# A change to a kernel

A Trainium2 kernel in Tile. Each change is traced through the code before it is run; then its result is given, and at the end why.

## The inputs

From the reference program:

~~~python
D_MODEL = 1024
BATCH = 1
SEQ = 1024
DEPTH = 1
N_ATTN_HEADS = 8
ATTN_HEAD_DIM = 64
ATTN_WIDTH = N_ATTN_HEADS * ATTN_HEAD_DIM
N_REC_HEADS = 4
REC_HEAD_DIM = 128
REC_WIDTH = N_REC_HEADS * REC_HEAD_DIM
D_MIX = ATTN_WIDTH + REC_WIDTH
IN_COLS = 3 * ATTN_WIDTH + N_ATTN_HEADS + 4 * REC_WIDTH
SPLIT_POINTS = (ATTN_WIDTH, 2 * ATTN_WIDTH, 3 * ATTN_WIDTH,
                3 * ATTN_WIDTH + N_ATTN_HEADS,
                3 * ATTN_WIDTH + N_ATTN_HEADS + REC_WIDTH,
                3 * ATTN_WIDTH + N_ATTN_HEADS + 2 * REC_WIDTH,
                3 * ATTN_WIDTH + N_ATTN_HEADS + 3 * REC_WIDTH)
D_FF = 2816
CONV_WIDTH = 3
FOX_BLOCK = 128
HGRN_CHUNK = 64
LN_EPS = 1e-5
RMS_EPS = 1e-6
DEEPNORM_ALPHA = (2.0 * DEPTH) ** 0.25
DEEPNORM_BETA = (8.0 * DEPTH) ** -0.25
kernel_name = 'hybrid_fox_hgrn2_deepnorm'
_drawn_inputs = setup_inputs
def setup_inputs(seed: int = 0) -> dict:
    key = jax.random.key(seed)
    ks = jax.random.split(key, 17)
    def nrm(k, shape, scale):
        return jax.random.normal(k, shape, jnp.float32) * scale
    col_scale = jnp.concatenate([
        jnp.ones((2 * ATTN_WIDTH,), jnp.float32),
        jnp.full((ATTN_WIDTH,), DEEPNORM_BETA, jnp.float32),
        jnp.ones((N_ATTN_HEADS + 2 * REC_WIDTH,), jnp.float32),
        jnp.full((REC_WIDTH,), DEEPNORM_BETA, jnp.float32),
        jnp.ones((REC_WIDTH,), jnp.float32)])
    return {
        'x': nrm(ks[0], (BATCH, SEQ, D_MODEL), 1.0),
        'ln_emb_g': 1.0 + nrm(ks[1], (D_MODEL,), 0.05),
        'ln_emb_b': nrm(ks[2], (D_MODEL,), 0.02),
        'w_in': nrm(ks[3], (DEPTH, D_MODEL, IN_COLS), D_MODEL ** -0.5) * col_scale,
        'fox_f_bias': 1.0 + nrm(ks[4], (DEPTH, N_ATTN_HEADS), 0.1),
        'fox_norm_g': 1.0 + nrm(ks[5], (DEPTH, ATTN_WIDTH), 0.05),
        'hgrn_lower_bounds': nrm(ks[6], (DEPTH, REC_WIDTH), 0.1),
        'hgrn_norm_g': 1.0 + nrm(ks[7], (DEPTH, REC_WIDTH), 0.05),
        'w_o': nrm(ks[8], (DEPTH, D_MIX, D_MODEL), D_MIX ** -0.5 * DEEPNORM_BETA),
        'ln_mix_g': 1.0 + nrm(ks[9], (DEPTH, D_MODEL), 0.05),
        'ln_mix_b': nrm(ks[10], (DEPTH, D_MODEL), 0.02),
        'w_up': nrm(ks[11], (DEPTH, D_MODEL, 2 * D_FF), D_MODEL ** -0.5 * DEEPNORM_BETA),
        'conv_w': nrm(ks[12], (DEPTH, CONV_WIDTH, 2 * D_FF), CONV_WIDTH ** -0.5),
        'conv_b': nrm(ks[13], (DEPTH, 2 * D_FF), 0.02),
        'w_down': nrm(ks[14], (DEPTH, D_FF, D_MODEL), D_FF ** -0.5 * DEEPNORM_BETA),
        'ln_ffn_g': 1.0 + nrm(ks[15], (DEPTH, D_MODEL), 0.05),
        'ln_ffn_b': nrm(ks[16], (DEPTH, D_MODEL), 0.02),
    }
def setup_inputs(seed=0):
    import zlib
    import numpy as np
    out = dict(_drawn_inputs(seed))
    spreads = {}
    factors = {'fox_f_bias': 3.291,
     'fox_norm_g': 3.367,
     'hgrn_norm_g': 5.851,
     'ln_mix_b': 2.9,
     'conv_b': 8.0,
     'ln_ffn_b': 2.86}
    for name, (base, spread) in spreads.items():
        noise = np.random.default_rng([zlib.crc32(name.encode()), seed]).standard_normal(out[name].shape)
        drawn = base * np.exp(spread * noise) if base else spread * noise
        out[name] = __import__('jax').numpy.asarray(drawn.astype(out[name].dtype))
    for name, factor in factors.items():
        out[name] = (out[name] * factor).astype(out[name].dtype)
    return out
~~~

## The kernel

This version passes the check below. Parts that the changes do not touch are left out, as marked.

~~~python
import math
from contextlib import ExitStack
import numpy as np
import concourse.bass as bass
import concourse.tile as tile
from concourse import mybir
F32 = mybir.dt.float32
F32R = mybir.dt.float32r
BF16 = mybir.dt.bfloat16
U8 = mybir.dt.uint8
AF = mybir.ActivationFunctionType
ALU = mybir.AluOpType
AX = mybir.AxisListType
PSUM = bass.MemoryType.PSUM
P = 128
S = 1024
D = 1024
NT = S // P
KT = D // P
# ... lines 20 to 27 left out
KH = KT // 2
ALPHA = 2.0 ** 0.25
# ... lines 30 to 41 left out
LNT = ""
LNX = ('M', 'PS', 'P', 'P')
LNXP = (2, 3)
# ... lines 45 to 65 left out
XK = 8
LNO = ''
# ... lines 68 to 77 left out
XT = 1
# ... lines 79 to 92 left out
KORD = [4, 5, 6, 7, 0, 1, 2, 3]
# ... lines 94 to 99 left out
C_ID, C_ONE, C_BD, C_TRI, C_OH, C_RST = 0, 128, 256, 384, 512, 513
# ... lines 101 to 109 left out
def body(tc, x, rows, fbias, pp, wi, wt, wo, wup, wdn, cst, msk, out):
    nc = tc.nc
    mm = nc.tensor.matmul
    act = nc.scalar.activation
    tt = nc.vector.tensor_tensor
    ts = nc.vector.tensor_scalar
    stt = nc.vector.scalar_tensor_tensor
    def f(ap):
        return ap.bitcast(F32)
    top = ExitStack()
    with top:
        pool = lambda es, name, bufs=1, side="left", **kw: es.enter_context(
            tc.tile_pool(name=name, bufs=bufs, side=side, reuse_waits="tile", **kw))
# ... lines 123 to 126 left out
        a1d = tc.dram_tile([NT, P, D], F32, name="a1d")
        wp = pool(top, "wp", 2, "right")
        cp = pool(top, "cst")
# ... lines 130 to 142 left out
        ident = ct[:, C_ID:C_ID + P]
        ones = ct[:, C_ONE:C_ONE + P]
        bdiag = ct[:, C_BD:C_BD + P]
        rst = cp.tile([P, S], F32, name="rst", tag="rst")
# ... lines 147 to 155 left out
        crow = cp.tile([P, S], F32R, name="crow", tag="crow")
# ... lines 157 to 160 left out
            mraw = wp.tile([P, S], F32, name="wraw", tag="wraw")
# ... lines 162 to 173 left out
        def load_w(src, th="whi", tl="wlo"):
            raw = wp.tile([P, KT, P], F32, name="wraw", tag="wraw")
            nc.sync.dma_start(raw, src.rearrange("p (k c) -> p k c", k=KT))
            hi = wp.tile([P, KT, P], F32R, name="whi", tag=th)
            lo = (cp if tl == "rst" else wp).tile([P, KT, P], F32R, name="wlo", tag=tl)
# ... lines 179 to 198 left out
        last_mm = [None]
# ... lines 200 to 206 left out
        def ln_stats(pl, src, mode=""):
            st = pl.tile([P, 12], F32, name="lnst", tag="lnst", bufs=2)
            nc.vector.bn_stats(st[:, 0:6], src[:, 0:512])
            nc.vector.bn_stats(st[:, 6:12], src[:, 512:1024])
            mv = pl.tile([P, 4], F32, name="lnmv", tag="lnmv", bufs=2)
# ... lines 212 to 214 left out
        def ln_rstd(mv, pe):
            (nc.gpsimd.tensor_scalar if pe else ts)(mv[:, 1:2], mv[:, 1:2], LN_EPS, None, ALU.add)
            nc.gpsimd.tensor_tensor(mv[:, 2:3], mv[:, 1:2], mhalf, ALU.pow)
# ... lines 218 to 229 left out
        def layer_norm(pl, src, dst, g, b, add=tt, mode=None):
            mode = LNO if mode is None else mode
            mv = ln_stats(pl, src, mode)
            if "S" in mode:
                stt(dst, src, mv[:, 0:1], g, ALU.subtract, ALU.mult)
                stt(dst, dst, mv[:, 2:3], b, ALU.mult, ALU.add)
                return
            ln_shift(mv, "M" in mode)
            ln_scale(mv, dst, src, g, "M" in mode)
            add(dst, dst, b, ALU.add)
        def bcast_row(pl, r, name, tag=None):
# ... lines 241 to 257 left out
        with ExitStack() as es:
# ... lines 259 to 275 left out
            def load_wi(ks):
                for k in ks:
                    raw = wr.tile([P, 520], F32, name="wir", tag="wir")
# ... lines 279 to 297 left out
            def norm_T(i):
# ... lines 299 to 301 left out
                if i < NSTT:
                    mv = ln_stats(p2, y, LNT)
# ... lines 304 to 316 left out
            for i in range(NT):
# ... lines 318 to 328 left out
                hk = [(h, k) for h in range(2) for k in range(KT)] if i >= XK else \
# ... lines 330 to 343 left out
        def qk_proj(p, o, getps, rawt=None):
            for nm, src, sca in (("q", wt[p], 0.125), ("k", wt[4 + p], 1.0)):
# ... lines 346 to 348 left out
                for h in range(2):
# ... lines 350 to 352 left out
                    if rawt:
                        raw = rawt(h)
# ... lines 355 to 362 left out
        def v_proj(p, getps, vtile, vstage, getpt, rawt=None):
# ... lines 364 to 372 left out
            for h in range(2):
# ... lines 374 to 382 left out
                if rawt and (RV3 if p == 3 else RV):
                    raw = rawt(h)
# ... lines 385 to 396 left out
        def chain(*gens):
            for g in gens:
                yield from g
        gv = pool(qkp_es, "gv")
# ... lines 401 to 404 left out
        with ExitStack() as es:
# ... lines 406 to 433 left out
            for hf in range(2):
                pc = cyc()
                for j in range(4):
                    nc.tensor.transpose(out=pc[0:NAH, j * P:(j + 1) * P], in_=fa[:, hf * 4 + j, :],
                                        identity=ident)
# ... lines 439 to 501 left out
            def hgrn(h):
# ... lines 503 to 507 left out
                pl = sh.tile([P, S], F32R, name="dpl", tag="s")
# ... lines 509 to 517 left out
                for lv in LEVELS:
# ... lines 519 to 565 left out
                    for hf in range(2):
# ... lines 567 to 585 left out
                        else:
                            m = MASKED.index(lv)
                            later = lambda t: t.rearrange("p c (n h w) -> p c n h w", n=nc_, h=2)[:, :, :, 1, :]
                            if lv > 1:
                                src = later(pdv)
                            else:
                                src = pd[:, hf * 256:(hf + 1) * 256].rearrange("p (c n w) -> p c n w", c=4, w=1)
# ... lines 593 to 609 left out
                for hf in range(2):
                    pd = cyc()
                    for j in range(4):
                        c0 = (hf * 4 + j) * CH
                        nc.tensor.transpose(out=pd[:, j * CH:(j + 1) * CH], in_=kd[:, c0:c0 + CH],
                                            identity=ident)
                    (nc.scalar.copy if KDTE == "scalar" else nc.vector.tensor_copy)(kdT[:, hf * 512:(hf + 1) * 512], pd)
                yield
                st = S_("st")
                for hf in range(2):
# ... lines 620 to 624 left out
                    for j in range(4 if hf == 0 else 3):
                        c = hf * 4 + j
                        dst = st[:, (c + 1) * P:(c + 2) * P]
# ... lines 628 to 635 left out
                for hf in range(2):
                    for j in range(4):
                        c = hf * 4 + j
                        dst = po_[hf][:, j * P:(j + 1) * P]
# ... lines 640 to 666 left out
            for h in range(NRH):
                gp = hgrn_proj(h + 1) if h + 1 < NRH else chain(
# ... lines 669 to 672 left out
                for _ in hgrn(h):
                    for _ in range(NH if h + 1 < NRH else NL):
                        c0 = tc.cur_priority
                        tc.cur_priority = c0 + FILLH
                        next(gp, None)
                        tc.cur_priority = c0
                for _ in gp:
                    pass
        irp_es.close()
        woh = Groups(xp, "xhi", range(KT // XG - 1, -1, -1))
        wol = Groups(xp, "xlo", range(KT // XG - 1, -1, -1))
        m3 = {}
        gb1 = []
        xrs = {}
# ... lines 687 to 689 left out
        def fetch_wo(ki):
            raw = wp.tile([P, D], F32, name="wraw", tag="wlo" if ki in (2, 3) else "wraw")
            nc.sync.dma_start(raw, wo[KORD[ki]])
            raws_wo[ki] = raw
        def load_wo(ki):
            k = KORD[ki]
            raw = raws_wo.pop(ki)
            for c in range(WOC):
                cs = slice(c * D // WOC, (c + 1) * D // WOC)
                nc.scalar.copy(woh[:, k, cs], raw[:, cs])
                (nc.gpsimd.tensor_tensor if ki in WOP else tt)(wol[:, k, cs], raw[:, cs], f(woh[:, k, cs]), ALU.subtract)
            if ki + 4 < KT:
                fetch_wo(ki + 4)
        def load_rec(i, first=False):
            c = slice(i * P, (i + 1) * P)
            pl, tg = (cp, "rst") if first else (qkp, ("qh", "kh")[i % 2])
            mr = pl.tile([P, 2, 4, P], F32R, name="mr", tag=tg)
            for j in range(2):
                ld = nc.sync.dma_start(f(mr[:, j]), mixd[j, 4:8, :, c].rearrange("k p c -> p k c"))
                if first:
                    tc.keep_in_program_order(ld)
            mxs[i, 0] = mr
            nc.sync.dma_start(xrs[i], xres[i])
        def load_att(i, n=3):
            c = slice(i * P, (i + 1) * P)
# ... lines 715 to 721 left out
        def load_late(i):
            c = slice(i * P, (i + 1) * P)
# ... lines 724 to 727 left out
        def lhs(i, j, k):
            if k >= 4:
                return mxs[i, 0][:, j, k - 4, :]
            if k == 2 and i in late:
                return m3["late"][:, i % 4, j]
            if k < 3:
                return mxs[i, 1][:, j, k, :]
            return m3["hl"][j][:, i * P:(i + 1) * P]
        def o_step(ps, i, h, k, first, last):
            hs = slice(h * 512, (h + 1) * 512)
            for n, (j, r) in enumerate(((0, woh), (0, wol), (1, woh))):
                mm(ps, lhsT=lhs(i, j, k), rhs=r[:, k, hs], start=first and n == 0, stop=last and n == 2)
        with ExitStack() as es:
# ... lines 741 to 745 left out
            def raw_half(h):
                if h == 0:
                    rq.append(cp.tile([P, S], F32, name="rq", tag="rst"))
# ... lines 749 to 756 left out
            oht = cp.tile([P, S], F32R, name="oht", tag="crow")
            act(oht, rst, AF.Identity, scale=0.0, bias=ct[:, C_OH:C_OH + 1])
            def head_load(hd_):
                o = qk[hd_ // 2]
                par = hd_ % 2
                d = stk[par]
                s = slice(64 * par, 64 * par + 64)
                r = slice(64 - 64 * par, 128 - 64 * par)
                a = 64 * (1 - par)
                dm = lambda dst, src: nc.sync.dma_start(f(dst), f(src))
                if hd_ < 2:
# ... lines 768 to 772 left out
                dm(d["k1"][s], o["kh"][s])
                dm(d["k1"][r], o["kh"][s])
                dm(d["k2"][s], o["kl"][s])
                dm(d["q2"][a:a + 16], oht[hd_ * 16:(hd_ + 1) * 16])
                dm(d["k2"][a + 32:a + 48], oht[hd_ * 16:(hd_ + 1) * 16])
                if hd_ == 0:
# ... lines 779 to 783 left out
            def scores(hd_, m):
                d = stk[hd_ % 2]
                prb = []
                for t in range(2):
# ... lines 788 to 794 left out
                    qs = slice(i * P, (i + 1) * P)
                    for st_i, (qn, kn) in enumerate((("q1", "k1"), ("q2", "k2"))):
                        for h in range(0, n, 512):
                            w = min(512, max(256, n - h))
                            mm(ps[:, h:h + w], lhsT=d[qn][:, qs], rhs=d[kn][:, h:h + w],
                               start=st_i == 0, stop=st_i == 1 and h + 512 < n)
                    pe = mm(ps[:, i * P:n], lhsT=idb, rhs=trib, start=False, stop=True)
                    hook.append(pe.ins)
                    sml = cp.tile([P, 4], F32, name="sml", tag="sml", bufs=4)
# ... lines 804 to 808 left out
            def normalize(prb):
                for pr, sml, n in prb:
                    nc.vector.reciprocal(sml[:, 2:3], sml[:, 1:2])
                    ts(pr[:, 0:n], pr[:, 0:n], sml[:, 2:3], None, ALU.mult)
            def weighted(hd_, m, prb, u, fill):
                par = hd_ % 2
                s = slice(64 * par, 64 * par + 64)
                nk = 2 * m + 2
                pth, ptl = [], []
                for kb in range(0, nk, 2):
# ... lines 819 to 822 left out
                    last = kb == nk - 2
                    if last:
# ... lines 825 to 827 left out
                    for j in range(2):
                        for t in range(2):
                            if last and j == 1 and t == 0:
                                continue
                            pe = nc.tensor.transpose(out=pt[:, j, t * P:(t + 1) * P],
                                                in_=prb[t][0][:, (kb + j) * P:(kb + j + 1) * P],
                                                identity=ident)
                    hook.append(pe.ins)
                    if not last:
                        nc.scalar.copy(hi, pt)
                        tt(lo, pt, f(hi), ALU.subtract)
                    else:
                        nc.scalar.copy(hi[:, 0], pt[:, 0])
                        tt(lo[:, 0], pt[:, 0], f(hi[:, 0]), ALU.subtract)
                        nc.scalar.copy(hi[:, 1, P:], pt[:, 1, P:])
                        tt(lo[:, 1, P:], pt[:, 1, P:], f(hi[:, 1, P:]), ALU.subtract)
                    fill()
                for _ in range(((NFM4 if hd_ in (4, 5) else NFM)[m] if hd_ < 6 else NF3) - nk // 2):
                    fill()
                pv = smt(2)
                for kb in range(nk):
                    for n, pt in enumerate((pth, ptl)):
                        mm(pv[:, 0:2 * P], lhsT=vres[hd_ // 2][kb // 4][:, kb % 4, par, :], rhs=pt[kb],
                           start=kb == 0 and n == 0, stop=kb == nk - 1 and n == 1)
                ul = a2.tile([64, 2 * P], F32, name="ul", tag="ul", bufs=1)
                cpy(ULE)(ul, pv[64:128, 0:2 * P])
                tt(u[s, m * 2 * P:(m + 1) * 2 * P], pv[0:64, 0:2 * P], ul, ALU.add)
            def rms_out(p, u, sq, mh, ml, lo, hi_):
                cs = slice(lo, hi_)
                act(sq, u[:, cs], AF.Square)
                for h in range(0, hi_ - lo, 512):
                    hs = slice(h, min(h + 512, hi_ - lo))
                    pr = smt(2)
                    w = hs.stop - h
                    mm(pr[:, 0:w], lhsT=bdiag, rhs=sq[:, hs], start=True, stop=True)
                    act(sq[:, hs], pr[:, 0:w], AF.Ln, bias=reps)
                act(sq, sq, AF.Exp, scale=-0.5)
                stt(u[:, cs], u[:, cs], ppt[:, PP_FOX + p:PP_FOX + p + 1], sq, ALU.mult, ALU.mult)
# ... lines 866 to 868 left out
            def pair_out(p, m, u):
                if p not in mhs:
                    mhs[p] = gv.tile([P, S], F32R, name="amh", tag="g0")
# ... lines 872 to 875 left out
                cs = slice(lo, hi_)
# ... lines 877 to 879 left out
            def pair3_out(m, u):
                if "hl" not in m3:
                    m3["hl"] = [wp.tile([P, S], F32R, name=f"m3{j}", tag="wlo") for j in range(2)]
# ... lines 883 to 888 left out
            def pre_out():
                for ki in range(4):
                    fetch_wo(ki)
                xrs[7] = wp.tile([P, D], F32, name="xr", tag="whi")
                load_rec(7, True)
            def early_out():
# ... lines 895 to 897 left out
                for i, ks in JOBS:
                    while (2 not in done and 2 in ks) or (i < 7 and 7 not in loaded):
                        yield
                    new = (i, 1) not in mxs
                    if new:
                        if i < 7:
                            xrs[i] = wp.tile([P, D], F32, name="xr", tag="whi" if (i % 2 if XT else i > 5) else "wraw")
# ... lines 905 to 909 left out
                    if 3 in ks and not gb1:
                        gb1.append(bcast_row(gv, 2, "g1r", "g0"))
                        gb1.append(bcast_row(cp, 3, "b1r", "crow"))
                    for h in range(2):
                        hs = slice(h * 512, (h + 1) * 512)
                        ps = jt()
                        for ki, k in enumerate(ks):
                            if i == 7 and h == 0 and new:
                                load_wo(ki + 1)
                            while k == 3 and (3, i // 2) not in done:
                                yield
                            o_step(ps, i, h, k, ki == 0, k == ks[-1])
                            yield
                        if new:
                            stt(xrs[i][:, hs], xrs[i][:, hs], ALPHA, ps, ALU.mult, ALU.add)
                        else:
                            tt(xrs[i][:, hs], xrs[i][:, hs], ps, ALU.add)
                    if i == 7 and new:
                        load_wo(7)
                    if 3 in ks:
                        layer_norm(cp, xrs[i], xrs[i], *gb1)
# ... lines 931 to 934 left out
            def cpy(e):
                return nc.scalar.copy if e == "scalar" else nc.vector.tensor_copy
            def fill():
# ... lines 938 to 941 left out
                with tc.issue_after(at) if at is not None else ExitStack():
                    r = next(gp, 0) is None
# ... lines 944 to 947 left out
            def mark(h):
                qready.add(h)
                yield from ()
# ... lines 951 to 954 left out
            for n in range(len(steps) + 1):
                cur = nxt
                nxt = None
                if n < len(steps):
                    h, m = steps[n]
                    if m == 3 and h % 2 == 0:
# ... lines 961 to 964 left out
                        if h < 6:
                            gp = chain(qk_proj(h // 2 + 1, qk[h // 2 + 1], lambda _: jt(), rawt),
                                       mark(h + 2),
                                       v_proj(h // 2 + 1, lambda _: jt(),
                                              lambda: a1.tile([P, S], F32, name="vt", tag="asq"),
                                              (lambda h: a2.tile([P, S], F32R, name="vst", tag="vhl")) if h == 2 else
                                              (lambda h: gv.tile([P, S], F32R, name="vst", tag=("g1", "g2")[h])), lambda h: smt(VTB[h]), rawt))
                            if h == 4 and EO:
                                gp = chain(gp, mark(99), early_out())
# ... lines 974 to 979 left out
                if cur is not None:
                    h, m, prb = cur
                    weighted(h, m, prb, us[h // 2], fill)
                if nxt is not None:
                    normalize(nxt[2])
                    if nxt[0] % 2 == 1 and nxt[1] == 0:
                        while (99 not in qready or nxt[0] == NAH - 1) and fill():
                            pass
# ... lines 988 to 993 left out
                if cur is not None:
# ... lines 995 to 997 left out
                    elif h % 2 == 1:
                        c0 = tc.cur_priority
                        tc.cur_priority = c0 + POP
                        pair_out(h // 2, m, us[h // 2])
                        tc.cur_priority = c0
                        if m == 0:
                            done.add(h // 2)
        ep_es.close()
        f1a = pool(qkp_es, "f1a")
        x1_es = ExitStack()
        x1p = pool(x1_es, "x1p")
        X = {}
        def xcomb(pl, *names):
            for n in names:
                X[n] = [pl.tile([P, KH, 512], F32R, name=f"x{n}{q}", tag=f"x{n}{q}") for q in ("h", "l")]
# ... lines 1013 to 1019 stand in the diff
            tt(lo, psv, f(hi), ALU.subtract)
# ... lines 1021 to 1046 stand in the diff
                else:
                    xr = o2.tile([P, D], F32, name="xr", tag="xr")
                xrs[i] = xr
# ... lines 1050 to 1067 stand in the diff
            ups = [pool(up_es, "up0", 1, space=PSUM)]
# ... lines 1069 to 1120 stand in the diff
                    cw = lambda q: ppt[:, PP_CW + 3 * t + q:PP_CW + 3 * t + q + 1]
                    act(y, c, AF.Identity, scale=cw(2), bias=ppt[:, PP_CB + t:PP_CB + t + 1])
                    for d in (1, 2):
                        stt(y[:, d:], c[:, 0:S - d], cw(2 - d), y[:, d:], ALU.mult, ALU.add)
                def outs(self):
                    self.y = (qkp.tile([P, S], F32, name="ya", tag=("qh", "ql", "kh")[self.p % 3]),
                              qkp.tile([P, S], F32, name="yu", tag="kl"))
                def step(self, n):
                    a, u, s1, u2, u4 = self.a, self.u, self.s1, self.u2, self.u4
                    if n == 1:
                        self.mul(1, u[:, 0])
                        nc.scalar.copy(s1, u[:, 0])
                    if n == 2:
                        self.mul(2, a[:, 0])
                        tt(a[:, 0], a[:, 0], s1, ALU.add)
                    if n == 6:
                        self.mul(6, u[:, 0], False)
                        nc.scalar.copy(u2, u[:, 0])
                    if n == 7:
                        self.mul(7, a[:, 1])
                    if n == 5:
                        self.mul(5, u[:, 0], False)
                        nc.scalar.copy(u4, u[:, 0])
                    if n == 3:
                        self.mul(3, u[:, 0], False)
                        tt(u[:, 1], a[:, 1], u4, ALU.add)
                        self.outs()
                        self.conv(1)
                    if n == 4:
                        self.mul(4, a[:, 1], False)
# ... lines 1151 to 1176 stand in the diff
                        self.outs()
# ... lines 1178 to 1183 stand in the diff
                    tt(ya, ya, yu, ALU.mult)
                    half = NFF // 2
                    if j < half:
                        ys[j] = ya
                        nc.gpsimd.dma_start(hd_[0, j], ya[:, L])
                        return
                    m = j - half
                    ye = ys.pop(m)
                    tail = self.p == NFF - 1
                    sa, sb = (pl.tile([P, 2, 512], F32, name="sab", tag=tg)
                              for pl, tg in (((qkp, "ql"), (cp, "crow")) if tail else ((gv, "g0"), (gv, "g1"))))
                    tt(sb[:, 0], ye[:, L], ye[:, R], ALU.subtract)
                    tt(sa[:, 0], ye[:, R], ya[:, R], ALU.add)
                    tt(sa[:, 1], sa[:, 0], ye[:, L], ALU.subtract)
                    tt(sb[:, 1], ya[:, L], sa[:, 1], ALU.subtract)
# ... lines 1199 to 1208 stand in the diff
            g.first_step(n)
        nxt = Gate(1)
        nxt.step(1)
        g.first_step(7)
        nxt.step(2)
        with ExitStack() as es:
            f1b = pool(es, "f1b")
            EXTRA += [(f1b, "w3"), (f1b, "w4"), (f1b, "w5")]
            for p in range(1, NFF):
                g, nxt = nxt, (Gate(p + 1) if p + 1 < NFF else None)
                for n, of in ((6, g), (7, g), (5, g), (1, nxt), (3, g), (2, nxt), (4, g)):
                    if of is not None:
                        of.step(n)
        x1_es.close()
        x2_es.close()
        up_es.close()
        with ExitStack() as es:
            dl = pool(es, "dl")
            dr = pool(es, "dr", 1, "right")
            f2 = pool(es, "f2", 2)
            NM = NFF // 2
            chunks = [(m, min(2, NM - m)) for m in range(0, NM, 2)]
            acc = dl.tile([P, NT, D], F32, name="acc")
            k0, k1 = ([(dr if c < 4 else dl).tile([P, n, D], F32, name=f"k{q}", tag=f"k{q}{c}")
                       for c, (m, n) in enumerate(chunks)] for q in (0, 1))
            ring = [(f1a, f"w{n}") for n in range(3)] + [(f1a, "trw")] + [(wp, "wlo"), (wp, "wlo"), (wp, "whi"), (wp, "whi"),
                    (cp, "rst"), (gv, "g1"), (gv, "g2")]
            rn = [0]
            def rt(n):
                pl, tg = ring[rn[0] % len(ring)]
# ... lines 1239 to 1258 stand in the diff
                sets[q] = [dn[q].tile([P, 512], F32, name=f"p{'sb'[q]}{n}", tag=f"ps{n}") for n in range(4)]
            fresh(0)
            seq = [(1, 0, (0, L), 0, 1, 0), (5, 3, (0, L), 1, 1, 1), (6, 4, (0, L), 0, 0, 0), (2, 1, (1, L), 1, 1, 1),
                   (7, 5, (0, R), 0, 0, 0), (3, 6, (1, R), 1, 1, 1), (4, 2, (0, L), 0, 0, 1)]
            pre = {1: (0, L), 5: (0, R), 6: (1, R), 2: (1, L)}
            gb2 = []
            def final(i, hs, ps, first):
                pass
            def finish(i, t):
                st, mv = t
                yf = qkp.tile([P, S], F32, name="yf", tag=("ql", "kh", "kl")[i % 3])
                g2, b2 = gb2
                nc.vector.bn_aggr(mv[:, 0:2], st)
                ln_rstd(mv, "P" in LNF)
                if i >= NT - 1:
                    tc.cur_priority += FPR
                    for lo, hi in zip(TCUT, TCUT[1:]):
                        hs = slice(lo, hi)
                        stt(yf[:, hs], acc[:, i, hs], mv[:, 0:1], g2[:, hs], ALU.subtract, ALU.mult)
                    for lo, hi in zip(TOUT, TOUT[1:]):
                        hs = slice(lo, hi)
                        stt(yf[:, hs], yf[:, hs], mv[:, 2:3], b2[:, hs], ALU.mult, ALU.add)
                        nc.sync.dma_start(out[i * P:(i + 1) * P, hs], yf[:, hs])
                    return
                ln_shift(mv, "M" in LNF)
                for h in range(2):
                    hs = slice(h * 512, (h + 1) * 512)
                    ln_scale(mv, yf[:, hs], acc[:, i, hs], g2[:, hs], "M" in LNF)
                    gt_(yf[:, hs], yf[:, hs], b2[:, hs], ALU.add)
                    nc.sync.dma_start(out[i * P:(i + 1) * P, hs], yf[:, hs])
            def stats(i):
                return (f2.tile([P, 24], F32, name="fst", tag=f"fst{i}", bufs=1),
                        f2.tile([P, 4], F32, name="fmv", tag=f"fmv{i}", bufs=1))
            sts = {}
            def part(pr, c):
                n, ai, (q, hs), bset, first, last = pr
                m, nm = chunks[c]
                if n in pre:
# ... lines 1297 to 1307 stand in the diff
                    fresh(1)
                with tc.issue_after(last_mm[0].ins):
                    for z in range(nm):
                        for t in range(4):
                            for l, r in ((ah, bh), (ah, bl), (al, bh)):
                                last_mm[0] = mm(sets[bset][t], lhsT=l[:, z, t * P:(t + 1) * P], rhs=r[:, z],
                                                start=bool(first and m + z == 0 and l is ah and r is bh),
# ... lines 1315 to 1328 stand in the diff
                if n == 4:
                    for c, (m, nm) in enumerate(chunks):
                        tt(k0[c][:, :, L], k1[c][:, :, L], k0[c][:, :, L], ALU.subtract)
                    for c, (m, nm) in enumerate(chunks):
                        pl = dr if c < 4 else dl
                        bt = pl.tile([P, 2, nm, 512], F32R, name="b7", tag=f"k1{c}")
                        dsplit2(k0[c][:, :, L], bt[:, 0], bt[:, 1])
                        ar = araw(ai, m, nm)
                        at = pl.tile([P, 2, nm, 512], F32R, name="a7", tag=f"k0{c}")
                        dsplit2(ar, at[:, 0], at[:, 1])
                        tiles.append((at[:, 0], at[:, 1], bt[:, 0], bt[:, 1]))
                    for t in range(4):
                        i = 4 + t
                        ps = sets[0][t]
                        cuts = (0, 256, 512) if t == 3 else (0, 512)
                        for lo, hi in zip(cuts, cuts[1:]):
                            cs = slice(lo, hi)
                            for c, (m, nm) in enumerate(chunks):
                                ah, al, bh, bl = tiles[c]
                                for z in range(nm):
                                    for l, r in ((ah, bh), (ah, bl), (al, bh)):
                                        lm = m + z == NM - 1 and l is al
                                        mm(ps[:, cs], lhsT=l[:, z, t * P:(t + 1) * P], rhs=r[:, z, cs],
                                           start=False, stop=lm, skip_group_check=True)
                            stt(acc[:, i, cs], acc[:, i, cs], ALPHA, ps[:, cs], ALU.mult, ALU.add)
                            for u in range(lo // 256, hi // 256):
                                nc.vector.bn_stats(sts[i][0][:, 6 * u:6 * u + 6], acc[:, i, u * 256:(u + 1) * 256])
                        finish(i, sts[i])
# ... lines 1357 to 1363 stand in the diff
                    for nm_, r_, (pl, tg) in (("g2", 4, (dl, "g2r")), ("b2", 5, (qkp, "qh"))):
                        gb2.append(bcast_row(pl, r_, nm_, tg))
                bk = sets[bset]
                for t in range(4):
                    a = lambda i, h_: acc[:, i, h_]
                    if n == 1:
                        stt(a(t, L), a(t, L), ALPHA, bk[t], ALU.mult, ALU.add)
                    if n == 5:
                        stt(a(t, R), a(t, R), ALPHA, bk[t], ALU.mult, ALU.add)
                        stt(a(4 + t, R), a(4 + t, R), ALPHA, bk[t], ALU.mult, ALU.add)
                    if n == 6:
                        tt(a(t, R), bk[t], a(t, R), ALU.add)
                    if n == 2:
                        tt(a(t, L), bk[t], a(t, L), ALU.add)
                        sts[t] = stats(t)
                        nc.vector.bn_stats(sts[t][0][:, 0:6], acc[:, t, L])
                    if n == 7:
                        tt(a(4 + t, R), bk[t], a(4 + t, R), ALU.add)
                        sts[4 + t] = stats(4 + t)
                        for u in (2, 3):
                            nc.vector.bn_stats(sts[4 + t][0][:, 6 * u:6 * u + 6], acc[:, 4 + t, u * 256:(u + 1) * 256])
                    if n == 3:
                        tt(a(t, R), bk[t], a(t, R), ALU.add)
                        nc.vector.bn_stats(sts[t][0][:, 6:12], acc[:, t, R])
                        finish(t, (sts[t][0][:, 0:12], sts[t][1]))
        qkp_es.close()
def _consts():
# ... lines 1391 to 1402 left out
    for n, hs in enumerate(MASKED):
# ... lines 1404 to 1410 left out
def kernel(**inputs):
    import concourse.bacc as bacc
    from concourse.bass_utils import run_bass_kernel_spmd
    a = {k: np.asarray(v) for k, v in inputs.items()}
    w = a["w_in"][0]
    def coltiles(m):
        n = m.shape[1] // P
        return m.reshape(KT, P, n, P).transpose(2, 1, 0, 3).reshape(n, P, KT * P)
# ... lines 1419 to 1421 left out
    wt = np.concatenate([coltiles(m) for m in (q_a, k_a, q_r, f_r, g_r, v_a)], axis=0)
    wi = np.concatenate([i_r[:, :256], f_a[:, :4], i_r[:, 256:], f_a[:, 4:]], axis=1)
    wu = coltiles(a["w_up"][0])
    order = [n * NFF + j for j in range(NFF) for n in range(2)]
    wu = wu[order]
# ... lines 1427 to 1434 left out
    ins = {
        "x": a["x"][0], "rows": rows, "fbias": a["fox_f_bias"], "pp": pp,
        "wi": wi.reshape(KT, P, 520), "wt": wt,
        "wo": a["w_o"][0].reshape(KT, P, D), "wup": wu, "wdn": a["w_down"][0].reshape(NFF, P, D),
# ... lines 1439 to 1442 left out
    for n, v in ins.items():
# ... lines 1444 to 1452 left out
~~~

## The check

Each version is built for the chip and then run in the instruction-level simulator with its race detector on. The run must end, and the outputs must be finite and agree with the reference within bounds. A version can fail by a data race, a semaphore race, a deadlock, NaN or inf, wrong values, a read of memory that it has not written, or a refusal by the build. The simulator fills memory that was never written with NaN and refuses most reads of bytes that still belong to an earlier tile. Tile gives a tile its slot at its first write; tiles of one tag take their slots in the order in which the code first writes them, while other ready work may be reordered; a deadlock over slots is found when the kernel is built.

## Change 1, to the kernel above

~~~diff
--- before.py
+++ after.py
@@ -1013,7 +1013,7 @@
         def unit(n, src, i):
             ps = cyc()
             for k in range(KH):
-                nc.tensor.transpose(out=ps[:, k * P:(k + 1) * P], in_=src[:, k * P:(k + 1) * P], identity=ident)
+                tr = nc.tensor.transpose(out=ps[:, k * P:(k + 1) * P], in_=src[:, k * P:(k + 1) * P], identity=ident)
             psv = ps.rearrange("p (k c) -> p k c", k=KH)
             hi, lo = (t[:, :, i * P:(i + 1) * P] for t in X[n])
             nc.scalar.copy(hi, psv)
@@ -1021,26 +1021,50 @@
         L, R = slice(0, 512), slice(512, S)
         gt_ = nc.gpsimd.tensor_tensor
         xcomb(x1p, "22", "s1", "11")
+        slot_n = [1]
+        slot_tags = [(f1a, f"w{n}") for n in range(3)] + [(wp, "wlo"), (wp, "wlo")]
+        EXTRA = []
+        def slot():
+            tags = slot_tags + EXTRA
+            pl, tg = tags[slot_n[0] % len(tags)]
+            slot_n[0] += 1
+            return pl.tile([P, 2, KH, P], F32R, name="w", tag=tg)
+        def prep(j):
+            early = j == 0
+            wa, wu = (pl.tile([P, KT, P], F32, name="wraw", tag=tg)
+                      for pl, tg in (((gv, "g1"), (cp, "rst")) if early else ((wp, "wraw"), (wp, "whi"))))
+            for n, w in enumerate((wa, wu)):
+                nc.sync.dma_start(w, wup[2 * j + n].rearrange("p (k c) -> p k c", k=KT))
+            t12, t34 = (pl.tile([P, 2, KH, P], F32, name="wt", tag=tg)
+                        for pl, tg in ((f1a, "trw"), (f1a, "w0") if early else (cp, "crow")))
+            b11, b21, b12, b22 = wa[:, 0:KH], wa[:, KH:], wu[:, 0:KH], wu[:, KH:]
+            tt(t12[:, 0], b12, b11, ALU.subtract)
+            tt(t12[:, 1], b22, t12[:, 0], ALU.subtract)
+            tt(t34[:, 0], b22, b12, ALU.subtract)
+            tt(t34[:, 1], b21, t12[:, 1], ALU.subtract)
+            return {1: b11, 2: b21, 3: b22, 4: t34[:, 1], 5: t12[:, 0], 6: t12[:, 1], 7: t34[:, 0]}
+        def split_w(w, n):
+            sl = slot()
+            nc.scalar.copy(sl[:, 0], w[n])
+            tt(sl[:, 1], w[n], f(sl[:, 0]), ALU.subtract)
+            return sl
+        w0 = prep(0)
+        early_w = {n: split_w(w0, n) for n in (5, 4)}
         with ExitStack() as es:
             o2 = pool(es, "o2", 3)
             def second_half(i):
                 y = xrs[4 + i]
                 nc.gpsimd.dma_start(a1d[4 + i], y)
                 unit("22", y[:, R], i)
-                gt_(y[:, R], y[:, L], y[:, R], ALU.add)
+                tt(y[:, R], y[:, L], y[:, R], ALU.add)
                 unit("s1", y[:, R], i)
-            def first_half(i):
-                nc.gpsimd.dma_start(a1d[i], xrs[i])
-                unit("11", xrs[i][:, L], i)
-            def both_halves(i):
+            s4s = {}
+            def sums(i):
                 y, z = xrs[i], xrs[4 + i]
                 tt(z[:, R], z[:, R], y[:, L], ALU.subtract)
-                gt_(z[:, L], y[:, L], z[:, L], ALU.subtract)
-                tt(y[:, L], y[:, R], z[:, R], ALU.subtract)
-                unit("12", y[:, R], i)
-                unit("s2", z[:, R], i)
-                unit("s4", y[:, L], i)
-                unit("s3", z[:, L], i)
+                tt(z[:, L], y[:, L], z[:, L], ALU.subtract)
+                s4s[i] = f1a.tile([P, 512], F32, name="s4", tag="u2") if i == 0 else y[:, L]
+                tt(s4s[i], y[:, R], z[:, R], ALU.subtract)
             for i in (3, 2, 1, 0):
                 if i == 3:
                     xr = gv.tile([P, D], F32, name="xr", tag="g2")
@@ -1050,18 +1074,34 @@
                 load_rec(i)
                 load_att(i)
                 ps = bigt()
-                for ki, k in enumerate(KORD):
+                hk = [(k, h) for k in KORD for h in range(2)] if i else [(k, h) for h in range(2) for k in KORD]
+                for k, h in hk:
+                    hs = slice(h * 512, (h + 1) * 512)
                     for nn, (j, r) in enumerate(((0, woh), (0, wol), (1, woh))):
-                        for h in range(2):
-                            hs = slice(h * 512, (h + 1) * 512)
-                            mm(ps[:, hs], lhsT=lhs(i, j, k), rhs=r[:, k, hs],
-                               start=ki == 0 and nn == 0, stop=ki == KT - 1 and nn == 2)
-                stt(xr, xr, ALPHA, ps, ALU.mult, ALU.add)
-                layer_norm(cp, xr, xr, *gb1, add=nc.gpsimd.tensor_tensor if i in LNXP else tt, mode=LNX[i])
-                second_half(i)
-                if i < 3:
-                    first_half(i + 1)
-            first_half(0)
+                        last_mm[0] = mm(ps[:, hs], lhsT=lhs(i, j, k), rhs=r[:, k, hs],
+                                        start=k == KORD[0] and nn == 0, stop=k == KORD[-1] and nn == 2)
+                if i:
+                    stt(xr, xr, ALPHA, ps, ALU.mult, ALU.add)
+                    layer_norm(cp, xr, xr, *gb1, mode="S")
+                else:
+                    st = cp.tile([P, 12], F32, name="lnst", tag="lnst", bufs=2)
+                    mv = cp.tile([P, 4], F32, name="lnmv", tag="lnmv", bufs=2)
+                    for h, hs in enumerate((L, R)):
+                        stt(xr[:, hs], xr[:, hs], ALPHA, ps[:, hs], ALU.mult, ALU.add)
+                        nc.vector.bn_stats(st[:, 6 * h:6 * h + 6], xr[:, hs])
+                    nc.vector.bn_aggr(mv[:, 0:2], st)
+                    ln_rstd(mv, False)
+                    for hs in (L, R):
+                        stt(xr[:, hs], xr[:, hs], mv[:, 0:1], gb1[0][:, hs], ALU.subtract, ALU.mult)
+                    for hs in (L, R):
+                        stt(xr[:, hs], xr[:, hs], mv[:, 2:3], gb1[1][:, hs], ALU.mult, ALU.add)
+                nc.gpsimd.dma_start(a1d[i], xr)
+                if i > 1:
+                    second_half(2 * i - 3)
+                    second_half(2 * i - 4)
+                if i:
+                    unit("11", xr[:, L], i)
+                    sums(i)
             xp_es.close()
             big_es.close()
             up_es = ExitStack()
@@ -1069,52 +1109,33 @@
             x2_es = ExitStack()
             x2p = pool(x2_es, "x2p", 1, "right")
             xcomb(x2p, "12", "s2", "s3", "s4")
-            slot_n = [0]
-            slot_tags = [(f1a, f"w{n}") for n in range(3)] + [(wp, "wlo"), (wp, "wlo")]
-            EXTRA = []
-            def slot():
-                tags = slot_tags + EXTRA
-                pl, tg = tags[slot_n[0] % len(tags)]
-                slot_n[0] += 1
-                return pl.tile([P, 2, KH, P], F32R, name="w", tag=tg)
-            def prep(j):
-                early = j == 0
-                wa, wu = (pl.tile([P, KT, P], F32, name="wraw", tag=tg)
-                          for pl, tg in (((gv, "g1"), (cp, "rst")) if early else ((wp, "wraw"), (wp, "whi"))))
-                for n, w in enumerate((wa, wu)):
-                    nc.sync.dma_start(w, wup[2 * j + n].rearrange("p (k c) -> p k c", k=KT))
-                t12, t34 = (pl.tile([P, 2, KH, P], F32, name="wt", tag=tg) for pl, tg in ((f1a, "trw"), (cp, "crow")))
-                b11, b21, b12, b22 = wa[:, 0:KH], wa[:, KH:], wu[:, 0:KH], wu[:, KH:]
-                tt(t12[:, 0], b12, b11, ALU.subtract)
-                tt(t12[:, 1], b22, t12[:, 0], ALU.subtract)
-                tt(t34[:, 0], b22, b12, ALU.subtract)
-                tt(t34[:, 1], b21, t12[:, 1], ALU.subtract)
-                return {1: b11, 2: b21, 3: b22, 4: t34[:, 1], 5: t12[:, 0], 6: t12[:, 1], 7: t34[:, 0]}
             XOF = {1: "11", 2: "12", 3: "s4", 4: "22", 5: "s1", 6: "s2", 7: "s3"}
-            def product(w, n, ps, first, last):
-                sl = slot()
-                nc.scalar.copy(sl[:, 0], w[n])
-                tt(sl[:, 1], w[n], f(sl[:, 0]), ALU.subtract)
+            def product(sl, n, ps, first):
                 xh, xl = X[XOF[n]]
-                with tc.issue_after(last_mm[0].ins):
-                  for k in range(KH):
-                    for q, (wq, xq) in enumerate(((0, xh), (0, xl), (1, xh))):
-                      last_mm[0] = mm(ps, lhsT=sl[:, wq, k], rhs=xq[:, k], start=bool(first and k == 0 and q == 0),
-                           stop=k == KH - 1 and q == 2, skip_group_check=True)
+                for k in range(KH):
+                    with tc.issue_after(last_mm[0].ins):
+                        for q, (wq, xq) in enumerate(((0, xh), (0, xl), (1, xh))):
+                            last_mm[0] = mm(ps, lhsT=sl[:, wq, k], rhs=xq[:, k], start=bool(first and k == 0 and q == 0),
+                                            stop=k == KH - 1 and q == 2, skip_group_check=True)
+                    yield
             hd_ = tc.dram_tile([7, NFF // 2, P, 512], F32, name="hd")
             ys = {}
             jorder = [m + q * (NFF // 2) for m in range(NFF // 2) for q in (0, 1)]
             class Gate:
                 def __init__(self, p):
                     self.p, self.j = p, jorder[p]
-                    self.w = prep(self.j)
+                    self.w = prep(self.j) if p else w0
+                    self.early = {} if p else early_w
                     pl = ups[p % 2]
                     self.a, self.u = (pl.tile([P, 2, 512], F32, name=f"c{n}", tag=f"c{n}") for n in "au")
                     sv = gv.tile([P, 2, 512], F32, name="sv", tag="g2" if p else "g0")
                     self.s1, self.u4 = sv[:, 0], sv[:, 1]
                     self.u2 = f1a.tile([P, 512], F32, name="u2", tag="u2")
                 def mul(self, n, ps, first=True):
-                    product(self.w, n, ps, first, True)
+                    for _ in self.parts(n, ps, first):
+                        pass
+                def parts(self, n, ps, first=True):
+                    return product(self.early.pop(n, None) or split_w(self.w, n), n, ps, first)
                 def conv(self, n):
                     y, c = self.y[n], (self.a, self.u)[n].rearrange("p h c -> p (h c)")
                     t = 2 * self.j + n
@@ -1151,26 +1172,26 @@
                         tt(a[:, 1], a[:, 1], u2, ALU.add)
                         self.conv(0)
                         self.end()
-                def first_step(self, n):
+                def first_parts(self, n):
                     a, u, s1, u2, s5 = self.a, self.u, self.s1, self.u2, self.u4
+                    if n == 5:
+                        yield from self.parts(5, u[:, 0])
+                        nc.scalar.copy(s5, u[:, 0])
                     if n == 4:
-                        self.mul(4, a[:, 1])
-                    if n == 5:
-                        self.mul(5, u[:, 0])
-                        nc.scalar.copy(s5, u[:, 0])
+                        yield from self.parts(4, a[:, 1])
                     if n == 1:
-                        self.mul(1, a[:, 0])
+                        yield from self.parts(1, a[:, 0])
                         nc.scalar.copy(s1, a[:, 0])
                     if n == 6:
-                        self.mul(6, u[:, 1])
+                        yield from self.parts(6, u[:, 1])
                         tt(u2, u[:, 1], s1, ALU.add)
                     if n == 2:
-                        self.mul(2, a[:, 0], False)
+                        yield from self.parts(2, a[:, 0], False)
                     if n == 3:
-                        self.mul(3, u[:, 0], False)
+                        yield from self.parts(3, u[:, 0], False)
                         tt(u[:, 0], u[:, 0], u2, ALU.add)
                     if n == 7:
-                        self.mul(7, u[:, 1], False)
+                        yield from self.parts(7, u[:, 1], False)
                         tt(s1, u[:, 1], s1, ALU.add)
                         tt(u[:, 1], s5, s1, ALU.add)
                         tt(a[:, 1], a[:, 1], s1, ALU.add)
@@ -1178,6 +1199,9 @@
                         self.conv(1)
                         self.conv(0)
                         self.end()
+                def first_step(self, n):
+                    for _ in self.first_parts(n):
+                        pass
                 def end(self):
                     j, (ya, yu) = self.j, self.y
                     act(ya, ya, AF.Gelu)
@@ -1199,10 +1223,25 @@
                     for n, src in ((1, ya.rearrange("p (n c) -> p n c", n=2)), (3, sa), (5, sb)):
                         nc.gpsimd.dma_start(hd_[n:n + 2, m].rearrange("n p c -> p n c"), src)
             g = Gate(0)
-            for n in (4, 5, 1):
-                g.first_step(n)
-            for i in (3, 2, 1, 0):
-                both_halves(i)
+            def placed(n, src, i):
+                with tc.issue_after(last_mm[0].ins):
+                    unit(n, src, i)
+            work = chain(g.first_parts(5), g.first_parts(4))
+            for i in (3, 2, 1):
+                for n, src in (("12", xrs[i][:, R]), ("s2", xrs[4 + i][:, R]), ("s4", s4s[i]), ("s3", xrs[4 + i][:, L])):
+                    placed(n, src, i)
+                    next(work, None)
+            for _ in work:
+                pass
+            placed("11", xrs[0][:, L], 0)
+            sums(0)
+            placed("s2", xrs[4][:, R], 0)
+            work = g.first_parts(1)
+            for n, src in (("12", xrs[0][:, R]), ("s4", s4s[0]), ("s3", xrs[4][:, L])):
+                next(work)
+                placed(n, src, 0)
+            for _ in work:
+                pass
         small_es.close()
         ups.append(pool(up_es, "up1", 1, "right", space=PSUM))
         for n in (6, 2, 3):
@@ -1239,20 +1278,27 @@
                 rn[0] += 1
                 return pl.tile([P, n, 512], F32R, name="dw", tag=tg)
             an = [0]
+            last_ld, last_lo = [None], [None]
+            def fetch(dst, src):
+                with tc.issue_after(last_ld[0].ins) if last_ld[0] is not None else ExitStack():
+                    last_ld[0] = nc.sync.dma_start(dst, src)
+            def bsum(dst, a, b):
+                with tc.issue_after(last_lo[0].ins):
+                    tt(dst, a, b, ALU.subtract)
             def araw(i, m, n):
                 pl, tg = ((wp, "wraw"), (wp, "wraw"), (gv, "g0"))[an[0] % 3]
                 an[0] += 1
                 t = pl.tile([P, n, 512], F32, name="ar", tag=tg)
-                nc.sync.dma_start(t, hd_[i, m:m + n].rearrange("m p c -> p m c"))
+                fetch(t, hd_[i, m:m + n].rearrange("m p c -> p m c"))
                 return t
             def dsplit2(raw, hi, lo):
                 nc.scalar.copy(hi, raw)
-                tt(lo, raw, f(hi), ALU.subtract)
+                last_lo[0] = tt(lo, raw, f(hi), ALU.subtract)
                 return hi, lo
             def load_k(q, c, hs):
                 m, n = chunks[c]
                 src = wdn[q * NM + m:q * NM + m + n].rearrange("m p c -> p m c")
-                nc.sync.dma_start((k0, k1)[q][c][:, :, hs], src[:, :, hs])
+                fetch((k0, k1)[q][c][:, :, hs], src[:, :, hs])
             dn = [pool(es, f"dn{q}", 1, ("left", "right")[q], space=PSUM) for q in range(2)]
             sets = [None, None]
             def fresh(q):
@@ -1297,11 +1343,11 @@
                     load_k(pre[n][0], c, pre[n][1])
                 ar = araw(ai, m, nm)
                 if n == 5:
-                    tt(k0[c][:, :, L], k0[c][:, :, R], k0[c][:, :, L], ALU.subtract)
+                    bsum(k0[c][:, :, L], k0[c][:, :, R], k0[c][:, :, L])
                 if n == 6:
-                    tt(k0[c][:, :, L], k1[c][:, :, R], k0[c][:, :, L], ALU.subtract)
+                    bsum(k0[c][:, :, L], k1[c][:, :, R], k0[c][:, :, L])
                 if n == 7:
-                    tt(k0[c][:, :, R], k1[c][:, :, R], k0[c][:, :, R], ALU.subtract)
+                    bsum(k0[c][:, :, R], k1[c][:, :, R], k0[c][:, :, R])
                 ah, al = dsplit2(ar, rt(nm), rt(nm))
                 bh, bl = dsplit2((k0, k1)[q][c][:, :, hs], rt(nm), rt(nm))
                 if bset == 1 and c == 0:
@@ -1315,14 +1361,13 @@
                                                 stop=m + z == NM - 1 and l is al, skip_group_check=True)
             def residual(ts_, hs):
                 for i in ts_:
-                    nc.sync.dma_start(acc[:, i, hs], a1d[i][:, hs])
+                    fetch(acc[:, i, hs], a1d[i][:, hs])
             NCK = len(chunks)
             for c in range(NCK - 1):
                 part(seq[0], c)
             part(seq[1], 0)
             part(seq[1], 1)
             part(seq[0], NCK - 1)
-            residual(range(4), L)
             for pr in seq:
                 n, ai, (q, hs), bset, first, last = pr
                 tiles = []
@@ -1357,7 +1402,9 @@
                     continue
                 for c in range(0 if n not in (1, 5) else 2 if n == 5 else NCK, NCK):
                     part(pr, c)
-                if n == 1:
+                    if n == 5 and c == 2:
+                        residual(range(4), L)
+                if n == 5:
                     residual(range(8), R)
                 if n == 2:
                     residual(range(4, 8), L)
~~~

### Trace

1. The hunks, in order.
 - `unit`: the transpose result is bound to `tr`, which nothing printed reads.
 - The block with `slot`, `prep`, `split_w`: moved ahead of the output-projection loop. `slot_n` starts at 1, prep(0) takes gv g1, cp rst, f1a trw and f1a w0, and products 5 and 4 are split early.
 - `second_half`, `sums`: `gt_` becomes `tt`. s4 for i=0 goes to an f1a "u2" tile.
 - The i loop: new matmul order, a two-part layer norm for i=0, and the sums for i=3, 2, 1 moved inside the loop.
 - `product`: now a generator over k with one `issue_after` per k. `Gate` takes `w0` and `early_w` when p=0.
 - `first_parts`/`placed`: Gate 0's matmuls are interleaved with the transposes.
 - `fetch`, `bsum`, `last_ld`, `last_lo`: order edges on SP DMAs and DVE subtractions.
 - `part`: uses `bsum`.
 - `residual`: uses `fetch`. The call `residual(range(4), L)` leaves its place before `for pr in seq`.
 - The seq loop: that call comes back under `if n == 5 and c == 2`, and `residual(range(8), R)` moves from n == 1 to n == 5.

2. Early prep(0). Does it overwrite the layer-norm rows? gb1[0] is in gv g0 and gb1[1] in cp crow. prep(0) writes gv g1 and cp rst, with t34 in f1a w0 through `(f1a, "w0") if early else (cp, "crow")`. Neither row is touched. The i=3 `xr` is in gv g2, which is also separate. Gate 0's `sv` is in g0, and its first write is `nc.scalar.copy(s5, u[:, 0])`, after the last `gb1[0]` read in the code. Closed.

3. Slot ring, with `tags[slot_n[0] % 5]` from 1. Product 5 gets w1 and 4 gets w2. Then 1 gets wlo, 6 gets wlo, 2 gets w0 (5 % 5 = 0), 3 gets w1, Gate 1's first gets w2, and 7 gets wlo (8 % 5 = 3). Product 2's slot w0 still holds t34, and `7: t34[:, 0]` is read only by the split of 7, later in the code. Is that a cycle? The split of 7 reads t34 and writes a wlo tile, whose two predecessors of that tag are the tiles of 1 and 6. It needs product 1's matmuls finished, not product 2's. The edge in `product` covers only its matmuls, because `split_w` runs outside the `with`. So the split of 7 can be scheduled ahead of the split of 2 and free w0. This leans on reordering, but it is no cycle by the printed edges.

4. Data of the units. For i=3, `second_half(3)` and `second_half(2)` run before `sums(3)`. second_half(3) uses xrs[7]: "22" takes its R, then R becomes L+R and "s1" takes that. sums(3) then makes z.R = s1 − y.L, z.L = y.L − z.L and s4 = y.R − z.R. These are the arguments the removed `both_halves` used. i=2 calls second_half(1) and (0), so rows 4 to 7 are complete before the later sums. For i=3, 2, 1, `unit("11", xr[:, L], i)` precedes `sums(i)`, which overwrites y.L; for i=0, `placed("11", ...)` precedes `sums(0)`. All rows of "22" and "s1" exist before Gate 0's products 5 and 4. Product 1 needs "11" for i=0, placed before it. Closed.

5. s4 for i=0 in f1a "u2". Gate 0 also has a "u2" tile, whose first write is `tt(u2, u[:, 1], s1, ALU.add)` at n == 6. The s4 tile's last reader is `placed("s4", s4s[0])`, before that. Code order of first writes is s4, then u2. Closed.

6. The interleaving. `work` for products 5 and 4 yields 2·KH = 8 times, against 12 `next(work, None)` calls; the default absorbs the rest. In the i=0 loop `next(work)` is called three times on product 1, which yields KH = 4 times, so no StopIteration. `last_mm[0]` is set by the projection matmuls before the first `issue_after`. Closed.

7. The i=0 matmuls. hk runs h=0 over all k, then h=1. `start=k == KORD[0] and nn == 0` fires once per h, and each h covers 512 fp32, one 2 KiB bank. The Trainium skill's PSUM page puts a matmul's clearing of written bits at bank by quadrant, so the halves do not disturb each other. The last KORD entry with nn == 2 stops. Closed.

8. `bsum` and `fetch` edges. `last_lo[0]` is set by the first `dsplit2`, in `part(seq[0], 0)`, before any `bsum` (n 5, 6, 7). Each edge points to an earlier instruction in code order. Closed.

9. Residual. Who writes `acc` before its first read? `acc = dl.tile([P, NT, D], ...)` is a fresh tile, and the printed loader is `fetch(acc[:, i, hs], a1d[i][:, hs])`. Before the change, `residual(range(4), L)` stood ahead of `for pr in seq`. By hand after the change: the prologue runs part(seq[0], c) for c < NCK−1, part(seq[1], 0), part(seq[1], 1) and part(seq[0], NCK−1). None of these writes acc. `for pr in seq` begins with `(1, 0, (0, L), 0, 1, 0)`, so n = 1.

10. The trip n = 1: `range(0 if n not in (1, 5) else 2 if n == 5 else NCK, NCK)` is range(NCK, NCK), so it is empty and the inner `if n == 5 and c == 2` never runs. `if n == 5:` and `if n == 2:` are false. Then `bk = sets[bset]` and, for t = 0..3, `stt(a(t, L), a(t, L), ALPHA, bk[t], ALU.mult, ALU.add)`. This reads acc[:, t, 0:512] with no load issued. Could the DMA be reordered ahead? It is created only on the second trip, n = 5, at c = 2. That write follows a read and write of the same bytes, so dependency tracking places it after the `stt`.

11. The trip n = 5: c starts at 2 and the load of acc rows 0 to 3, L, is issued there, overwriting whatever n = 1 put down. So product 1 is lost from those rows too. `residual(range(8), R)` at n == 5 precedes the n == 5 `stt` on R, so R is sound. `residual(range(4, 8), L)` at n == 2 is unchanged and precedes the n == 4 use. Only the L half of rows 0 to 3 is broken. Could omitted code fill acc? The seq loop from its head to this `stt` is printed in full, and the pool is opened after the previous phase's pools close.

12. Weighing. Step 3 leans on reordering but has no cycle. Steps 9 to 11 fail on every schedule: the first `stt` at n = 1 reads bytes of a tile never written, left from another tile or NaN. The wrong values from the later overwrite would come after that. The forecast is a refused read of unwritten memory, at the first accumulate into acc.

Verdict before the run: it reads memory that it has not written, or goes out of bounds (chance of passing: 4 in 100).

### Result

The version read memory that it had not written, or went out of bounds.

~~~text
RuntimeError: Attempt to read data for sbuf tensor acc_9432 (id: 1059) accessed memory that's potentially conflicting with
  - x22h_5811 (line 1012, 
~~~

## Trying a fix

Step 10 names the fault. `acc_9432` (id 1059) is its `acc`; `x22h_5811`, line 1012, is the "22" tile that `xcomb` made, the bytes' earlier owner; the message is cut there. The left-half load must precede the trip n = 1, so that moved call returns.

~~~diff
--- before.py
+++ after.py
@@ -1369,4 +1369,5 @@
             part(seq[1], 1)
             part(seq[0], NCK - 1)
+            residual(range(4), L)
             for pr in seq:
                 n, ai, (q, hs), bset, first, last = pr
@@ -1403,6 +1404,4 @@
                 for c in range(0 if n not in (1, 5) else 2 if n == 5 else NCK, NCK):
                     part(pr, c)
-                    if n == 5 and c == 2:
-                        residual(range(4), L)
                 if n == 5:
                     residual(range(8), R)
~~~

The loads of rows 0 to 3, L, now precede the `stt` of n = 1, and nothing loads over its sum afterwards. The other `residual` calls already precede their uses. No tile or byte is added. The `fetch` chain puts these loads behind earlier ones only, and the "22" tile's readers do not depend on the down projection, so no cycle follows. A numeric or race fault hidden behind the refused read remains the main risk. Chance of passing: 88 in 100.

The patched version passed the check.

The run confirms that the loads ahead of the loop end the refused read and that the outputs agree; the patched version was not run on a chip. The patch cures the fault and gives up only the later place of the left-half load. "must precede the trip n = 1" is too strong: the four `stt` could instead move behind the load in trip n = 5, where `sets[0]` still holds product 1.

## Why change 1 failed

The check decides it: most reads of bytes that still belong to an earlier tile are refused, and the `stt` of n = 1 makes such a read. Before the change, the `residual(range(4), L)` ahead of `for pr in seq` protected the `stt` of n = 1. A chip would be harmed: by the code, the later load overwrites the accumulated half, so rows 0 to 3 lose product 1 and the ALPHA factor there.

The trace in hindsight. The forecast was right, and steps 9 to 11 decided it. The recount of steps 3 and 6 agrees: slots 3, 4, 0, 1, 2, 3 after the two early ones, 8 yields against 12 calls, and three `next(work)` against KH = 4.

Step 3 leaned on the scheduler moving the split of 7 ahead of the split of 2. The run reached the simulator, so the build found no slot deadlock, and the patched version keeps those lines and passes. The overwrite named in step 11 comes from the same move of the load, and the patch removes it too.

To carry over. When a load is moved from before a loop into a later trip of it, run every trip up to the load by hand, including trips whose inner range is empty, and check that every read of the loaded bytes, an accumulate included, comes behind the load.
